# A change to a kernel

A Trainium2 kernel in Tile for eight cores. Each change is traced through the code before it is run; then its result is given, and at the end why.

## The inputs

From the reference program:

~~~python
D_MODEL = 1024
BATCH = 1
SEQ = 512
DEPTH = 1
CHUNK = 64
SUB_CHUNK = 16
HG_DK = 128
HG_HEADS = D_MODEL // HG_DK
HG_DV = D_MODEL // HG_HEADS
HG_FD = HG_HEADS * HG_DK
HG_DI = HG_HEADS * HG_DV
LB_TAIL_LOGIT = 2.0
GM_BLOCK = 128
GM_WIDTH = D_MODEL
GM_GROUPS = 8
GM_CG = GM_WIDTH // GM_GROUPS
D_FF = -(-8 * D_MODEL // (3 * 256)) * 256
IN_WIDTH = 2 * HG_FD + 2 * HG_DI + 2 * GM_WIDTH + 2 * D_MODEL
IN_SPLITS = (HG_FD, 2 * HG_FD, 2 * HG_FD + HG_DI, 2 * HG_FD + 2 * HG_DI,
             2 * HG_FD + 2 * HG_DI + GM_WIDTH, 2 * HG_FD + 2 * HG_DI + 2 * GM_WIDTH,
             2 * HG_FD + 2 * HG_DI + 2 * GM_WIDTH + D_MODEL)
DEEPNORM_ALPHA = (2.0 * DEPTH) ** 0.25
DEEPNORM_BETA = (8.0 * DEPTH) ** -0.25
LN_EPS = 1e-5
RMS_EPS = 1e-6
kernel_name = "hybrid_hgrn2_gmlp_deepnorm_adaln_block"
_first_inputs = setup_float32
_narrow_inputs = setup_float32
~~~

The reference program's inputs, by name, type and shape, before any split over the cores:

~~~text
x: bfloat16 [1, 512, 1024]
c: bfloat16 [1, 1024]
w_ada: bfloat16 [1, 1024, 6144]
b_ada: bfloat16 [1, 6144]
w_in: bfloat16 [1, 1024, 8192]
b_gate: bfloat16 [1, 2, 1024]
hgrn_lb_logits: bfloat16 [2, 1024]
hgrn_norm_w: bfloat16 [1, 128]
w_proj_a: bfloat16 [1, 1024, 1024]
gmlp_ln_w: bfloat16 [1, 1024]
gmlp_ln_b: bfloat16 [1, 1024]
gmlp_ws: bfloat16 [1, 8, 128, 128]
gmlp_bs: bfloat16 [1, 8, 128]
w_proj_b: bfloat16 [1, 1024, 1024]
w_out: bfloat16 [1, 1024, 1024]
ln1_w: bfloat16 [1, 1024]
ln1_b: bfloat16 [1, 1024]
w_ffn_in: bfloat16 [1, 1024, 5632]
w_ffn_out: bfloat16 [1, 2816, 1024]
ln2_w: bfloat16 [1, 1024]
ln2_b: bfloat16 [1, 1024]
~~~

## The kernel

This version passes the check below. Parts that the changes do not touch are left out, as marked.

~~~python
from concourse import mybir
import concourse.bass as bass
from concourse.masks import make_identity
BF = mybir.dt.bfloat16
F32 = mybir.dt.float32
OP = mybir.AluOpType
AF = mybir.ActivationFunctionType
ET = mybir.EngineType
AXES = ("core_a", "core_b", "hbm")
GROUPS = [list(range(8))]
ALPHA = 2.0 ** 0.25
LN_EPS = 1e-5
RMS_EPS = 1e-6
LN_HALF = -0.6931471805599453
def input_shard_spec():
    return {
        "x": (None, AXES, None),
        "c": (None, AXES),
        "w_ada": (None, AXES, None),
        "w_ffn_out": (None, AXES, None),
        "w_proj_a": (None, None, AXES),
        "w_proj_b": (None, None, AXES),
# ... lines 23 to 29 left out
def kernel(tc, ins, outs):
    nc = tc.nc
    out = outs[0]
    V, S, G, T = nc.vector, nc.scalar, nc.gpsimd, nc.tensor
    D = nc.sync
    KORD = [0, 4, 1, 5, 2, 6, 3, 7]
    with tc.sbuf_pool(name="sb", bufs=1) as sb, tc.psum_pool(name="ps", bufs=1) as pp:
        TAGS = {"uT": "B", "hu": "B", "h1": "R1", "sf": "R1", "hn": "R2", "lf": "R2", "cu": "R3", "hA": "R3", "yA": "R1", "kv": "K4", "gt": "K4", "grow": "R4", "g2row": "R4"}
        def t(shape, dt, name):
            if name in TAGS:
                return sb.tile(shape, dt, name=name, tag=TAGS[name], bufs=1)
            return sb.tile(shape, dt, name=name)
        def bank(tag, bufs, dt=F32, n=512):
            return pp.tile([128, n], dt, name=tag, tag=tag, bufs=bufs)
        def zb():
            return bank("z", 3)
        def tb_(dt=F32):
            return bank("t", 2, dt, 512 if dt == F32 else 1024)
        def hb():
            return bank("h", 2)
        def sbk():
            return bank("s", 1)
        def after(dma, what, why):
            tc.add_manual_dep(dma.ins, what.ins.name,
                              mybir.DependencyInfo(mybir.DependencyClass.Sync, mybir.DependencyReason.DATA),
                              reason=why)
            return dma
# ... lines 57 to 67 left out
        with tc.collective(replica_groups=GROUPS, shared_outs=[d[:] for d in dests], sems=16) as cc, \
# ... lines 69 to 72 left out
            def gate():
                ngate[0] += 1
                return G.memset(gates[:, ngate[0]:ngate[0] + 1], 0.0)
            def send(dst, src, kind="gather"):
                r = sems.pop()
                kw = dict(repeat="R p f -> S p R f") if kind == "gather" else dict(rearrange="R p S f -> S p R f")
                inc = cc.remote_dma_broadcast_einops(dst, src, remote_sem=r, **kw)
                cc.wait_inc(r, inc, acquire=[dst])
# ... lines 81 to 93 left out
            def load_sec(name, s):
                w[name] = t([128, 8, 128], BF, "w_" + name)
                return D.dma_start(out=w[name][:], in_=win[:, :, bass.ds(pid * 128 + s * 1024, 128)])
# ... lines 97 to 112 left out
            foldm = fold[:].rearrange("p a b -> p (a b)")
            def pe_warm(n, alloc=tb_):
                pw_ = alloc()
                for _ in range(n):
                    T.matmul(pw_[:], idb[:], warm[:], start=True, stop=True)
            def bn_parts(bsts, nm):
                mv = t([128, 2], F32, nm + "mv")
                V.bn_aggr(mv[:], bsts)
                V.scalar_tensor_tensor(mv[:, 1:2], mv[:, 0:1], mv[:, 0:1], mv[:, 1:2], OP.mult, OP.add)
                return mv[:]
            def fold_stats(parts, nm, fm=None):
                ps = tb_()
                fm = foldm if fm is None else fm
                for i, p in enumerate(parts):
                    T.matmul(ps[:, 0:2], fm, p, start=i == 0, stop=i == len(parts) - 1)
                var = t([128, 1], F32, nm + "var")
                V.tensor_scalar(var[:], ps[:, 0:1], ps[:, 0:1], ps[:, 1:2], OP.mult, OP.subtract)
                V.tensor_scalar(var[:], var[:], -1.0, LN_EPS, OP.mult, OP.add)
                rs = t([128, 1], F32, nm + "rs")
                G.tensor_tensor(rs[:], var[:], mhalf[:, 0:1], OP.pow)
                return ps[:, 0:1], rs[:]
            junk = t([128, 512], BF, "junk")
            junkd = t([128, 512], BF, "junkd")
            def transpose_send(xn, m, r, dst, nm):
# ... lines 137 to 142 left out
                for j in range(2):
                    pt = tb_(BF)
                    for b in range(2):
                        T.transpose(pt[:, b * 128:(b + 1) * 128], hx[:, (2 * j + b) * 128:(2 * j + b + 1) * 128], idb[:])
                    pts.append(pt)
                V.tensor_copy(xs[:, 0:256], pts[0][:, 0:256])
                send(dst[:, 0, :, :], xs[:, 0:256])
                S.copy(xs[:, 256:512], pts[1][:, 0:256])
                send(dst[:, 1, :, :], xs[:, 256:512])
            def modulate(g, sc, sh, u):
                for kp in range(8):
                    k = KORD[kp]
                    o = u[:, kp, :].rearrange("p (r t) -> p r t", r=8)
                    i = g[:, kp // 4, :, (kp % 4) * 64:(kp % 4) * 64 + 64]
                    if kp in (2, 6):
                        S.activation(o, i, AF.Identity, scale=sc[:, k:k + 1], bias=sh[:, k:k + 1])
                    else:
                        V.tensor_scalar(o, i, sc[:, k:k + 1], sh[:, k:k + 1], OP.mult, OP.add)
            mod = t([128, 48], F32, "mod")
            def mod_send(lo, hi, dst, nm, part=None, alloc=tb_):
                n = hi - lo
                pm = alloc()
                for j in range(lo, hi):
                    T.matmul(pm[:, j - lo:j - lo + 1], wada[:, j * 128:(j + 1) * 128], cond[:], start=True, stop=True)
                if dst is None:
                    V.tensor_copy(part, pm[:, 0:n])
                else:
                    part = t([128, n], F32, nm)
                    cp = (V.tensor_copy if lo == 0 else S.copy)(part[:], pm[:, 0:n])
                    send(dst[:], part[:])
                    return cp
            def mod_fin(lo, hi, src):
                V.tensor_reduce(mod[:, lo:hi], src.rearrange("p r n -> p n r"), mybir.AxisListType.X, OP.add)
                V.tensor_tensor(mod[:, lo:hi], mod[:, lo:hi], vecT[:, lo:hi], OP.add)
            csig = t([128, 1], F32, "csig")
            idb = t([128, 128], BF, "idb")
# ... lines 179 to 187 left out
            m0, r0 = fold_stats([xst[:]], "x")
            mod_send(0, 16, mp0a, "mp0")
            pe_warm(1, hb)
            transpose_send(xr, m0, r0, xg, "x")
            gx = gate()
            pe_warm(4, hb)
            foldq = t([128, 4, 32], F32, "foldq")
            V.tensor_tensor(foldq[:], fold[:, 0, 0:32].unsqueeze(1).to_broadcast([128, 4, 32]),
# ... lines 196 to 206 left out
            PP = t([128, 8, 5, 4], F32, "PP")
            V.memset(PP[:], 1.0)
            V.tensor_reduce(mod[:, 0:16], mp0a[:].rearrange("p r n -> p n r"), mybir.AxisListType.X, OP.add)
            vecT = t([128, 54], F32, "vecT")
            pv = tb_(BF)
            T.transpose(pv[:, 0:54], vec[0:54, :], idb[0:54, 0:54])
            V.tensor_copy(vecT[:], pv[:, 0:54])
            V.tensor_scalar(vecT[:, 8:16], vecT[:, 8:16], 1.0, None, OP.add)
            V.tensor_tensor(mod[:, 0:16], mod[:, 0:16], vecT[:, 0:16], OP.add)
            pe_warm(2, hb)
            xq = t([128, 2, 256], BF, "xq")
            after(load_sec("u", 4), gx, "x first")
            wiv = t([128, 8, 256], BF, "wiv")
# ... lines 220 to 222 left out
            for a in range(2):
                D.dma_start(out=xq[:, a, :], in_=ins["x"][0, a * 32:a * 32 + 32, :].rearrange("t (q d) -> q t d", q=4))
            ws = t([128, 128], BF, "ws")
            D.dma_start(out=ws[:], in_=ins["gmlp_ws"][0, 0, :, :])
# ... lines 227 to 236 left out
            def load_row(n):
                rows[n] = t([128, 256], BF, n)
                return D.dma_start(out=rows[n][:], in_=ins[n][0, :].rearrange("(q d) -> q d", q=4)
                            .unsqueeze(1).to_broadcast([4, 32, 256]))
# ... lines 241 to 251 left out
            sels = {}
            for lo, n in ((16, 24), (40, 48)):
                sels[lo] = t([48, 8, 128], BF, "sel%d" % lo)
                G.tensor_copy(sels[lo][0:n, :, :], idb[0:n, lo:lo + 8].unsqueeze(2).to_broadcast([n, 8, 128]))
            ax = t([128, 2, 256], F32, "ax")
            uT = t([128, 8, 512], BF, "uT")
            modulate(xg, mod[:, 8:16], mod[:, 0:8], uT)
# ... lines 259 to 271 left out
            lnw = vecT[:, 53:54]
            def proj_mm(z, wt, kps):
                for kp in kps:
                    T.matmul(z[:], wt[:, KORD[kp], :], uT[:, kp, :], start=kp == 0, stop=kp == 7)
            def proj(wt):
                z = zb()
                proj_mm(z, wt, range(8))
                return z
            zf = zb()
            zq = zb()
            proj_mm(zf, w["f"], range(0, 4))
            proj_mm(zq, w["q"], range(0, 4))
            proj_mm(zf, w["f"], range(4, 8))
            proj_mm(zq, w["q"], range(4, 8))
            sf = t([128, 512], F32, "sf")
            S.activation(sf[:], zf[:], AF.Sigmoid)
            S.preload_act_table_set("natural_log_exp_and_others")
            HF = [slice(0, 256), slice(256, 512)]
            cu = t([128, 512], F32, "cu")
            lf = t([128, 512], F32, "lf")
            kk = t([128, 512], BF, "kk")
            iL = t([128, 512], BF, "iL")
            thq = t([128, 512], BF, "thq")
            Lt = cu[:].rearrange("p (c i s) -> p c i s", c=8, i=4)[:, :, :, 15]
            def decay(h):
                V.tensor_tensor_scan(cu[:, HF[h]], rst[:], sf[:, HF[h]], 1.0, OP.max, OP.mult)
            V.tensor_scalar(sf[:], sf[:], omlb[:], lb[:], OP.mult, OP.add)
            decay(0)
            V.tensor_scalar(kk[:], sf[:], -1.0, 1.0, OP.mult, OP.add)
            for h in range(2):
                S.activation(lf[:, HF[h]], sf[:, HF[h]], AF.Ln)
            for h in range(2):
                V.tensor_tensor_scan(lf[:, HF[h]], rsm[:], lf[:, HF[h]], 0.0, OP.mult, OP.add)
                S.activation(iL[:, HF[h]], lf[:, HF[h]], AF.Exp, scale=-1.0)
            q = t([128, 512], BF, "q")
            kU = t([128, 512], BF, "kU")
            ql = t([128, 512], BF, "ql")
            qC = t([128, 512], BF, "qC")
            kvd = kv[:].rearrange("p i c (j s) -> p i c j s", j=4)
            def v4(tile, h):
                return tile[:, HF[h]].rearrange("p (c j s) -> p c j s", c=4, j=4)
            def kside(h):
                cs = slice(4 * h, 4 * h + 4)
                for i in range(4):
                    V.tensor_tensor(PP[:, cs, i + 1, 0:i + 1], PP[:, cs, i, 0:i + 1],
                                    Lt[:, cs, i:i + 1].to_broadcast([128, 4, i + 1]), OP.mult)
                    V.tensor_tensor(kvd[:, i, cs, i, :], v4(kk, h)[:, :, i, :], v4(iL, h)[:, :, i, :], OP.mult)
                for j in range(3):
                    G.tensor_tensor(kvd[:, 3, cs, j, :], kvd[:, j, cs, j, :],
                                    PP[:, cs, 3, j:j + 1].to_broadcast([128, 4, 16]), OP.mult)
            def qside(h):
                cs = slice(4 * h, 4 * h + 4)
                for i in (2, 1):
                    for j in range(i):
                        V.tensor_tensor(kvd[:, i, cs, j, :], kvd[:, j, cs, j, :],
                                        PP[:, cs, i, j:j + 1].to_broadcast([128, 4, 16]), OP.mult)
            def qpart(h):
                V.scalar_tensor_tensor(q[:, HF[h]], thq[:, HF[h]], 1.0, zq[:, HF[h]], OP.add, OP.mult)
                V.scalar_tensor_tensor(ql[:, HF[h]], q[:, HF[h]], 0.5, cu[:, HF[h]], OP.mult, OP.mult)
            def kUside(h):
                cs = slice(4 * h, 4 * h + 4)
                for j in range(4):
                    G.tensor_tensor(v4(kU, h)[:, :, j, :], kvd[:, j, cs, j, :],
                                    PP[:, cs, 4, j:j + 1].to_broadcast([128, 4, 16]), OP.mult)
            def qCside(h):
                V.tensor_tensor(v4(qC, h), v4(ql, h),
                                PP[:, 4 * h:4 * h + 4, 0:4, 0:1].to_broadcast([128, 4, 4, 16]), OP.mult)
            vtok = t([128, 4, 128], BF, "vtok")
            vg = t([128, 4, 128], BF, "vg")
            vst = t([128, 16], F32, "vst")
            ziv = []
            def iv(hh, aa=(0, 1)):
                if aa[0] == 0:
                    ziv.append((zb() if hh == 0 else hb())[:].rearrange("p (a n) -> p a n", a=2))
                for a in aa:
                    tt = hh * 2 + a
                    for kp in range(8):
                        T.matmul(ziv[hh][:, a, :], uT[:, kp, tt * 128:(tt + 1) * 128], wiv[:, KORD[kp], :],
                                 start=kp == 0, stop=kp == 7)
            psc = {}
            A = t([128, 4, 128], BF, "A")
            G.memset(A[:], 0.0)
            zer = t([128, 128], BF, "zer")
            G.memset(zer[:], 0.0)
            kUT = t([128, 4, 128], BF, "kUT")
            def scores(h):
                p = sbk()
                for c in range(4 * h, 4 * h + 4):
                    o = (c % 2) * 64
                    b = (c % 4) // 2
                    for i in range(4):
                        T.matmul(p[o:o + 64, b * 64 + 16 * i:b * 64 + 16 * i + 16], kv[:, i, c, :],
                                 ql[:, c * 64 + 16 * i:c * 64 + 16 * i + 16], start=True, stop=True)
                for o in (0, 64):
                    V.tensor_tensor(A[o:o + 64, 2 * h:2 * h + 2, o:o + 64],
                                    p[o:o + 64, 0:128].rearrange("p (b m) -> p b m", b=2),
                                    mask[o:o + 64, :].unsqueeze(1).to_broadcast([64, 2, 64]), OP.mult)
            def kU_T(h):
                pk = tb_(BF)
                for b in range(2):
                    T.transpose(pk[:, b * 128:(b + 1) * 128], kU[:, (2 * h + b) * 128:(2 * h + b + 1) * 128], idb[:])
                V.tensor_copy(kUT[:, 2 * h:2 * h + 2, :], pk[:, 0:256].rearrange("p (b n) -> p b n", b=2))
            Sb = [None] * 8
            Sf = [None] * 8
            Us = {}
            def states_mm(h):
                pe_, po_ = hb(), tb_()
                last = 4 if h == 0 else 3
                U = [(pe_ if i % 2 == 0 else po_)[:, (i // 2) * 128:(i // 2) * 128 + 128] for i in range(last)]
                Us[h] = U
                for i in range(last):
                    n = 4 * h + i
                    o = (n % 2) * 64
                    T.matmul(U[i], kUT[o:o + 64, n // 2, :], vtok[o:o + 64, n // 2, :],
                             start=True, stop=True)
            def states_chain(h, idx, ceng=None):
                U = Us[h]
                for i in idx:
                    n = 4 * h + i
                    Sf[n] = t([128, 128], F32, "Sf%d" % n)
                    Sb[n] = t([128, 128], BF, "Sb%d" % n)
                    if n == 0:
                        V.tensor_copy(Sf[0][:], U[0])
                    else:
                        V.scalar_tensor_tensor(Sf[n][:], Sf[n - 1][:], PP[:, n, 4, 0:1], U[i],
                                               OP.mult, OP.add)
                    if ceng is None:
                        G.tensor_copy(Sb[n][:], Sf[n][:])
                    else:
                        S.copy(Sb[n][:], Sf[n][:])
            pos = {}
            def outs_(h, mid=None):
                po = hb() if h == 0 else sbk()
                pos[h] = po
                for b in range(2):
                    reg = po[:, b * 128:b * 128 + 128]
                    T.matmul(reg, A[:, 2 * h + b, :], vtok[:, 2 * h + b, :], start=True, stop=False)
                    if mid and b == 1:
                        mid()
                    for c in range(4 * h + 2 * b, 4 * h + 2 * b + 2):
                        o = (c % 2) * 64
                        T.matmul(reg[o:o + 64, :], qC[:, c * 64:(c + 1) * 64], Sb[c - 1][:] if c else zer[:],
                                 start=False, stop=True)
            oss = t([128, 4], F32, "oss")
            orr = t([128, 4], F32, "orr")
            on = t([128, 512], BF, "on")
            og = t([128, 512], BF, "og")
            gate_t = t([128, 512], BF, "gate_t")
            def rms_sq(h):
                for b in range(2):
                    S.activation(junk[:, 0:128], pos[h][:, b * 128:(b + 1) * 128], AF.Square,
                                 accum_out=oss[:, 2 * h + b:2 * h + b + 1])
            def rms_pow(h):
                s2 = slice(2 * h, 2 * h + 2)
                V.tensor_scalar(oss[:, s2], oss[:, s2], 1.0 / 128.0, RMS_EPS, OP.mult, OP.add)
                G.tensor_tensor(orr[:, s2], oss[:, s2], mhalf[:, 0:2], OP.pow)
            def rms_on(h):
                for b in range(2):
                    n = 2 * h + b
                    V.tensor_scalar(on[:, n * 128:(n + 1) * 128], pos[h][:, b * 128:(b + 1) * 128],
                                    orr[:, n:n + 1], None, OP.mult)
            def og_send(h, mid=None):
                pot = tb_(BF)
                for b in range(2):
                    if mid and b == 1:
                        mid()
                    T.transpose(pot[:, b * 128:(b + 1) * 128], on[:, (2 * h + b) * 128:(2 * h + b + 1) * 128], idb[:])
                V.scalar_tensor_tensor(og[:, HF[h]], pot[:, 0:256], nwh[:], gate_t[:, HF[h]], OP.mult, OP.mult)
                send(ogall[:, h, :, :], og[:, HF[h]])
            zu = proj(w["u"])
            S.activation(dum[:, 2:3], lnh[:], AF.Gelu)
            kside(0)
            qside(0)
            kUside(0)
            decay(1)
            G.memset(ws[0:64, 64:128], 0.0)
            def gelu_v(hh, mid=None):
                S.copy(vtok[:, hh * 2:hh * 2 + 2, :], ziv[hh][:, :, 0:128])
                if mid:
                    mid()
                for tt in (2 * hh, 2 * hh + 1):
                    S.activation(vg[:, tt, :], ziv[hh][:, tt % 2, 128:256], AF.Gelu, accum_out=vst[:, tt:tt + 1])
                    last = S.activation(junk[:, 0:128], vg[:, tt, :], AF.Square, accum_out=vst[:, 4 + tt:5 + tt])
                return last
            def row_parts(lo, n, f, alloc=tb_):
                pmt = alloc()
                T.transpose(pmt[0:n, 0:128], mod[:, 0:n], idf[:])
                modT = t([48, 128], BF, "modT%d" % lo)
                V.tensor_scalar(modT[0:n, :], pmt[0:n, 0:128], f, None, OP.mult)
                return modT
            def row_half(row, modT, lo, n, h, alloc=tb_, copy=True):
                pg = alloc()
                for b in range(4):
                    T.matmul(pg[:, b * 128:(b + 1) * 128], sels[lo][0:n, h * 4 + b, :], modT[0:n, :],
                             start=True, stop=True)
                if copy:
                    S.copy(row[:, h * 512:(h + 1) * 512], pg[:])
                return pg
            iv(0)
            iv(1, (0,))
            kside(1)
            kUside(1)
            kU_T(0)
            iv(1, (1,))
            def thq_():
                for h in range(2):
                    S.activation(thq[:, HF[h]], zq[:, HF[h]], AF.Tanh, scale=0.5)
            gelu_v(0, thq_)
            qpart(0)
            states_mm(0)
            scores(0)
            pw = sbk()
            mod_send(16, 24, None, "mp1", vst[:, 8:16], lambda: pw)
            states_chain(0, (0,))
            qCside(0)
            states_chain(0, (1,))
            kU_T(1)
            zg = zb()
            proj_mm(zg, w["g"], range(0, 2))
            gvl = gelu_v(1)
            send(mva[:], vst[:])
            states_mm(1)
            states_chain(0, (2,), 1)
            qside(1)
            states_chain(0, (3,), 1)
            ug = t([128, 512], BF, "ug")
            S.activation(ug[:], zu[:], AF.Gelu)
            G.tensor_scalar(ax[:], xq[:], ALPHA, None, OP.mult)
            qpart(1)
            pw = tb_(BF)
            T.transpose(pw[:, 0:128], ws[:], idb[:])
            wsT = t([128, 128], BF, "wsT")
            S.copy(wsT[:], pw[:, 0:128])
            proj_mm(zg, w["g"], range(2, 4))
            outs_(0)
            states_chain(1, (0,), 1)
            scores(1)
            pb = sbk()
            T.matmul(pb[:, 0:128], lnb_b[:], wsT[:], start=True, stop=False)
            T.matmul(pb[:, 0:128], ones1[:], bs_b[:], start=False, stop=True)
            hB = t([128, 128], F32, "hB")
            S.copy(hB[:], pb[:, 0:128])
            vt = t([128, 8], F32, "vt")
            V.tensor_reduce(vt[:], mva[:, :, 0:8].rearrange("p r n -> p n r"), mybir.AxisListType.X, OP.add)
            qCside(1)
            V.tensor_scalar(vt[:], vt[:], 1.0 / 1024.0, None, OP.mult)
            proj_mm(zg, w["g"], range(4, 8))
            rms_sq(0)
            rms_pow(0)
            states_chain(1, (1,), 1)
            vm2 = t([128, 4], F32, "vm2")
            V.tensor_tensor(vm2[:], vt[:, 0:4], vt[:, 0:4], OP.mult)
            states_chain(1, (2,), 1)
            V.tensor_tensor(vm2[:], vt[:, 4:8], vm2[:], OP.subtract)
            V.tensor_reduce(mod[:, 16:24], mva[:, :, 8:16].rearrange("p r n -> p n r"), mybir.AxisListType.X, OP.add)
            vrs = t([128, 4], F32, "vrs")
            V.tensor_scalar(vm2[:], vm2[:], LN_EPS, None, OP.add)
            G.tensor_tensor(vrs[:], vm2[:], mhalf[:], OP.pow)
            V.tensor_tensor(mod[:, 16:24], mod[:, 16:24], vecT[:, 16:24], OP.add)
            thg = t([128, 512], BF, "thg")
            S.activation(thg[:], zg[:], AF.Tanh, scale=0.5)
            zga = zb()
            outs_(1, lambda: proj_mm(zga, w["ga"], range(0, 1)))
            rms_sq(1)
            proj_mm(zga, w["ga"], range(1, 3))
            rms_on(0)
            V.scalar_tensor_tensor(gate_t[:], thg[:], 1.0, zg[:], OP.add, OP.mult)
            vmr = t([128, 4], F32, "vmr")
            V.scalar_tensor_tensor(vmr[:], vt[:, 0:4], -1.0, vrs[:], OP.mult, OP.mult)
            rms_pow(1)
            og_send(0)
            modT16 = row_parts(16, 24, 0.5)
            proj_mm(zga, w["ga"], range(3, 6))
            vn = t([128, 4, 128], BF, "vn")
            psv = hb()
            for tt in range(4):
                S.activation(vn[:, tt, :], vg[:, tt, :], AF.Identity, scale=vrs[:, tt:tt + 1], bias=vmr[:, tt:tt + 1])
            rms_on(1)
            def sv(tt):
                T.matmul(psv[:, tt * 128:(tt + 1) * 128], vn[:, tt, :], wsT[:], start=True, stop=True)
            sv(0)
            proj_mm(zga, w["ga"], range(6, 7))
            sv(1)
            proj_mm(zga, w["ga"], range(7, 8))
            zgb = zb()
            t1 = t([128, 4, 128], BF, "t1")
            gm = t([128, 512], BF, "gm")
            def t1_(h):
                V.scalar_tensor_tensor(t1[:, 2 * h:2 * h + 2, :],
                                       psv[:, HF[h]].rearrange("p (a n) -> p a n", a=2), lnw,
                                       hB[:].unsqueeze(1).to_broadcast([128, 2, 128]), OP.mult, OP.add)
            def gm_(h):
                r = V.tensor_tensor(gm[:, HF[h]], t1[:, 2 * h:2 * h + 2, :].rearrange("p a n -> p (a n)"),
                                    ug[:, HF[h]], OP.mult)
                send(gmall[:, h, :, :], gm[:, HF[h]])
                return r
            og_send(1, lambda: proj_mm(zgb, w["gb"], range(0, 1)))
            sv(2)
            sv(3)
            t1_(0)
            gm_(0)
            t1_(1)
            gmi = gm_(1)
            g1row = t([128, 1024], BF, "grow")
            row_half(g1row, modT16, 16, 24, 0)
            proj_mm(zgb, w["gb"], range(1, 3))
            row_half(g1row, modT16, 16, 24, 1)
            ga = t([128, 512], BF, "ga")
            S.activation(ga[:], zga[:], AF.Tanh, scale=0.5, bias=bgh[:, 0:1])
            proj_mm(zgb, w["gb"], range(3, 8))
            gb = t([128, 512], BF, "gb")
            S.activation(gb[:], zgb[:], AF.Tanh, scale=0.5, bias=bgh[:, 1:2])
            S.activation(dum[:, 1:2], mhalf[:, 0:1], AF.Sqrt, scale=-1.0)
            epsb = t([128, 1], F32, "epsb")
            G.memset(epsb[:], LN_EPS)
            wout = t([128, 8, 1024], BF, "wout")
            wov = ins["w_out"][0, :, :].rearrange("(k p) n -> p k n", p=128)
            after(D.dma_start(out=wpb[:, 4:8, :], in_=wpv[:, 4:8, :]), gvl, "exchange first")
            for lo, hi in ((0, 1), (1, 2), (2, 3), (3, 5), (5, 7), (7, 8)):
                d = D.dma_start(out=wout[:, lo:hi, :], in_=wov[:, lo:hi, :])
                if lo == 3:
                    after(d, gmi, "exchange first")
            def scale_wout(k, e=V):
                e.tensor_tensor(wout[:, k, :], wout[:, k, :], g1row[:], OP.mult)
            pya = zb()
            ta = t([128, 512], BF, "ta")
            tb = t([128, 512], BF, "tb")
            tm = t([128, 8, 64], BF, "tm")
            tmf = tm[:].rearrange("p a b -> p (a b)")
            for k in range(4):
                scale_wout(k)
            for k in (4, 5, 6):
                scale_wout(k, G)
            for h in range(2):
                for k in range(8):
                    T.matmul(pya[:, HF[h]], wpa[:, k, :], ogall[:, h, k, :], start=k == 0, stop=k == 7)
            V.scalar_tensor_tensor(ta[:], ga[:], 1.0, pya[:], OP.add, OP.mult)
            pybs = [hb(), zb()]
            for h in range(2):
                for k in range(8):
                    T.matmul(pybs[h][:, 0:256], wpb[:, k, :], gmall[:, h, k, :], start=k == 0, stop=k == 7)
                V.scalar_tensor_tensor(tb[:, HF[h]], gb[:, HF[h]], 1.0, pybs[h][:, 0:256], OP.add, OP.mult)
                tmi = V.tensor_tensor(tmf[:, HF[h]], ta[:, HF[h]], tb[:, HF[h]], OP.add)
            send(tr[:], tm[:], "a2a")
            scale_wout(7)
            wfi = ins["w_ffn_in"][0, :, :].rearrange("(k p) n -> p k n", p=128)
            wa = t([128, 8, 352], BF, "wa")
            wb = t([128, 8, 352], BF, "wb")
            load_row("ln1_w")
            load_row("ln1_b")
            wfo = t([128, 3, 1024], BF, "wfo")
            after(D.dma_start(out=wada[:, 3072:6144], in_=ins["w_ada"][0, :, 3072:6144]), tmi, "mix first")
            D.dma_start(out=wa[:], in_=wfi[:, :, bass.ds(pid * 352, 352)])
            QS = [slice(q * 32, q * 32 + 32) for q in range(4)]
            QC = [slice(q * 256, q * 256 + 256) for q in range(4)]
            def fold_mm(part, fm):
                ps = tb_()
                T.matmul(ps[:, 0:2], fm, part, start=True, stop=True)
                return ps
            def fold_var(ps, nm, root=True):
                var = t([128, 1], F32, nm + "var")
                V.tensor_scalar(var[:], ps[:, 0:1], ps[:, 0:1], ps[:, 1:2], OP.mult, OP.subtract)
                if root:
                    sd = t([128, 1], F32, nm + "sd")
                    S.activation(sd[:], var[:], AF.Sqrt, scale=-1.0, bias=epsb[:])
                    return sd
                V.tensor_scalar(var[:], var[:], -1.0, LN_EPS, OP.mult, OP.add)
                rs = t([128, 1], F32, nm + "rs")
                G.tensor_tensor(rs[:], var[:], mhalf[:, 0:1], OP.pow)
                return rs[:]
            def rcp(sd):
                V.reciprocal(sd[:], sd[:])
                return sd[:]
            pmx = [zb(), hb()]
            for a in range(2):
                T.matmul(pmx[a][:, 0:256], idf[:], ax[:, a, :], start=True, stop=False)
            pe_warm(2, sbk)
            for a in range(2):
                for k in (0, 1, 2, 3, 4, 5, 7, 6):
                    for q in range(4):
                        T.matmul(pmx[a][QS[q], 0:256], tr[:, k, a * 32:a * 32 + 32], wout[:, k, QC[q]],
                                 start=False, stop=k == 6)
            hbn = t([128, 2, 6], F32, "hbn")
            hA = t([128, 2, 256], F32, "hA")
            hn = t([128, 2, 256], F32, "hn")
            hst = t([128, 2, 2], F32, "hst")
            mv = [t([128, 2], F32, "mv%d" % a) for a in range(2)]
            f1 = [None, None]
            r1 = [None, None]
            def bn_a(a, src):
                V.bn_stats(hbn[:, a, :], src)
            def bn_b(a):
                V.bn_aggr(mv[a][:], hbn[:, a:a + 1, :])
            def bn_c(a):
                V.scalar_tensor_tensor(mv[a][:, 1:2], mv[a][:, 0:1], mv[a][:, 0:1], mv[a][:, 1:2], OP.mult, OP.add)
            def ln1_a(a):
                V.scalar_tensor_tensor(hA[:, a, :], pmx[a][:, 0:256], f1[a][:, 0:1], rows["ln1_w"][:],
                                       OP.subtract, OP.mult)
            def ln1_b(a):
                V.scalar_tensor_tensor(hn[:, a, :], hA[:, a, :], r1[a], rows["ln1_b"][:], OP.mult, OP.add,
                                       accum_out=hst[:, a, 0:1])
                S.activation(junk[:, 0:256], hn[:, a, :], AF.Square, accum_out=hst[:, a, 1:2])
            bn_a(0, pmx[0][:, 0:256])
            bn_b(0)
            bn_c(0)
# ... lines 677 to 681 left out
            bn_c(1)
            mp2i = mod_send(24, 48, mp2a, "mp2", alloc=sbk)
            f1[1] = fold_mm(mv[1][:], foldqm[:])
            after(D.dma_start(out=wb[:], in_=wfi[:, :, bass.ds(pid * 352 + 2816, 352)]), mp2i, "exchange first")
# ... lines 686 to 691 left out
            r2 = [fold_var(f2[0], "h2a"), None]
            pe_warm(5, sbk)
            ln1_b(1)
            hx = t([128, 2, 256], BF, "hx")
            hs = t([128, 2, 256], BF, "hs")
            def u2_x(a):
                V.tensor_scalar(hx[:, a, :], hn[:, a, :], f2[a][:, 0:1], rcp(r2[a]), OP.subtract, OP.mult)
                pt = tb_(BF)
                for b in range(2):
                    T.transpose(pt[:, b * 128:(b + 1) * 128], hx[:, a, b * 128:(b + 1) * 128], idb[:])
                return pt
            def scale_wfo(m, e=V):
                n = 128 if m < 2 else 96
                e.tensor_tensor(wfo[0:n, m, :], wfo[0:n, m, :], g2row[0:n, :], OP.mult)
            pt = u2_x(0)
            f2[1] = fold_mm(hst[:, 1, :], foldqs)
            mod_fin(24, 48, mp2a[:])
            hsi = S.copy(hs[:, 0, :], pt[:, 0:256])
            send(hg[:, 0, :, :], hs[:, 0, :])
            after(D.dma_start(out=wfo[:, 0, :], in_=ins["w_ffn_out"][0, 0:128, :]), hsi, "exchange first")
            r2[1] = fold_var(f2[1], "h2b")
            pe_warm(3, sbk)
            pt = u2_x(1)
            hsi = V.tensor_copy(hs[:, 1, :], pt[:, 0:256])
# ... lines 716 to 719 left out
            load_row("ln2_b")
            modT40 = row_parts(40, 48, 1.0, zb)
            pe_warm(2, sbk)
            g2row = t([128, 1024], BF, "g2row")
            pg2 = row_half(g2row, modT40, 40, 48, 0, zb, False)
            ha = t([128, 2, 256], F32, "ha")
            G.tensor_scalar(ha[:], hn[:], ALPHA, None, OP.mult)
            hu = t([128, 2, 8, 256], BF, "hu")
            gt = t([128, 2, 3, 256], BF, "gt")
            fp = t([128, 2, 8, 256], BF, "fp")
            def modulate2(a):
                for k in range(8):
                    o = hu[:, a, k, :].rearrange("p (r t) -> p r t", r=8)
                    i = hg[:, a, :, (k % 2) * 128 + (k // 2) * 32:(k % 2) * 128 + (k // 2) * 32 + 32]
                    if k in (2, 4, 7):
                        S.activation(o, i, AF.Identity, scale=mod[:, 32 + k:33 + k], bias=mod[:, 24 + k:25 + k])
                    else:
                        V.tensor_scalar(o, i, mod[:, 32 + k:33 + k], mod[:, 24 + k:25 + k], OP.mult, OP.add)
            def in_mm(pz, wt, a, m, k):
                n = 128 if m < 2 else 96
                T.matmul(pz[0:n, 0:256], wt[:, k, m * 128:m * 128 + n], hu[:, a, k, :], start=k == 0, stop=k == 7)
            def in_act(a, m, acc):
                n = 128 if m < 2 else 96
                sl = sb.tile([128, 256], BF, name="sl", bufs=2)
                S.activation(sl[0:n, :], acc[0][0:n, 0:256], AF.Silu)
                V.tensor_tensor(gt[0:n, a, m, :], acc[1][0:n, 0:256], sl[0:n, :], OP.mult)
            def ffn_in(a, m, mid=None):
                acc = (zb(), hb() if m < 2 else sbk())
                for i, wt in enumerate((wa, wb)):
                    for k in range(8):
                        in_mm(acc[i], wt, a, m, k)
                    if mid and i == 0:
                        mid()
                in_act(a, m, acc)
            def ffo(pf, a, s, ms):
                for m in ms:
                    n = 128 if m < 2 else 96
                    for q in range(4):
                        T.matmul(pf[QS[q], (s % 2) * 256:(s % 2) * 256 + 256],
                                 gt[0:n, a, m, s * 32:s * 32 + 32], wfo[0:n, m, QC[q]], start=m == 0, stop=m == 2)
            def ffn_out(a):
                banks = [zb(), hb(), zb(), hb()]
                for ms in ((0, 1), (2,)):
                    for i in range(4):
                        ffo(banks[i], a, 2 * i, ms)
                for i in range(4):
                    ffo(banks[i], a, 2 * i + 1, (0, 1, 2))
                    eng = V.tensor_copy if i % 2 == 0 else S.copy
                    last = eng(fp[:, a, 2 * i:2 * i + 2, :], banks[i][:].rearrange("p (a n) -> p a n", a=2))
                send(fr[:, a, :, :], fp[:, a, :, :], "a2a")
                return last
            yA = t([128, 2, 256], F32, "yA")
            yo = t([128, 2, 256], BF, "yo")
            psF = [None, None]
            fs = t([128, 256], F32, "fs")
            def fin_sum_v(j):
                c = slice(j * 128, j * 128 + 128)
                V.tensor_reduce(fs[:, c], fr[:, 0, :, c].rearrange("p r n -> p n r"), mybir.AxisListType.X, OP.add)
            def fin_stats_v():
                V.tensor_tensor(fs[:], fs[:], ha[:, 0, :], OP.add)
                psF[0] = fs
                bn_a(0, fs[:])
                bn_b(0)
                bn_c(0)
            def fin_sum(a, alloc, n):
                psF[a] = alloc()
                T.matmul(psF[a][:, 0:256], idf[:], ha[:, a, :], start=True, stop=False)
                pe_warm(n, hb)
                for r in range(8):
                    T.matmul(psF[a][:, 0:256], idb[:], fr[:, a, r, :], start=False, stop=r == 7)
                bn_a(a, psF[a][:, 0:256])
                bn_b(a)
                bn_c(a)
            def fin_norm(a):
                f3 = fold_mm(mv[a][:], foldqm[:])
                r3 = fold_var(f3, "y%d" % a, a == 1)
                V.scalar_tensor_tensor(yA[:, a, :], psF[a][:, 0:256], f3[:, 0:1], rows["ln2_w"][:], OP.subtract, OP.mult)
                V.scalar_tensor_tensor(yo[:, a, :], yA[:, a, :], rcp(r3) if a else r3, rows["ln2_b"][:], OP.mult, OP.add)
                send(fin[:, a, :, :], yo[:, a, :])
            def store(a, gate_on=None):
                for q in range(4):
                    d = D.dma_start(out=out[0, :, QC[q]].rearrange("(r a t) d -> a t r d", r=8, a=2)[a],
                                    in_=fin[QS[q], a, :, :])
                    if gate_on is not None and q == 0:
                        after(d, gate_on, "exchange first")
            modulate2(0)
            S.copy(g2row[:, 0:512], pg2[:])
            S.activation(dum[:, 3:4], lnh[:], AF.Silu)
            acc0 = (zb(), hb())
            acc1 = (zb(), hb())
            for k in range(8):
                for m, acc in enumerate((acc0, acc1)):
# ... lines 812 to 828 left out
            fin_stats_v()
            last = ffn_out(1)
            S.activation(dum[:, 0:1], mhalf[:, 0:1], AF.Sqrt, scale=-1.0)
            fin_norm(0)
            store(0, last)
            fin_sum(1, zb, 4)
            fin_norm(1)
            store(1)
~~~

## The check

Each version is built for the chip and then run in the instruction-level simulator with its race detector on. The run must end, and the outputs must be finite and agree with the reference within bounds. A version can fail by a data race, a semaphore race, a deadlock, NaN or inf, wrong values, a read of memory that it has not written, or a refusal by the build. The simulator fills memory that was never written with NaN and refuses most reads of bytes that still belong to an earlier tile. Tile gives a tile its slot at its first write; tiles of one tag take their slots in the order in which the code first writes them, while other ready work may be reordered; a deadlock over slots is found when the kernel is built.

## Change 1, to the kernel above

~~~diff
--- before.py
+++ after.py
@@ -325,9 +325,11 @@
                     for j in range(i):
                         V.tensor_tensor(kvd[:, i, cs, j, :], kvd[:, j, cs, j, :],
                                         PP[:, cs, i, j:j + 1].to_broadcast([128, 4, 16]), OP.mult)
-            def qpart(h):
-                V.scalar_tensor_tensor(q[:, HF[h]], thq[:, HF[h]], 1.0, zq[:, HF[h]], OP.add, OP.mult)
-                V.scalar_tensor_tensor(ql[:, HF[h]], q[:, HF[h]], 0.5, cu[:, HF[h]], OP.mult, OP.mult)
+            def qpart(h, which=(0, 1)):
+                if which in (0, (0, 1)):
+                    V.scalar_tensor_tensor(q[:, HF[h]], thq[:, HF[h]], 1.0, zq[:, HF[h]], OP.add, OP.mult)
+                if which in (1, (0, 1)):
+                    V.scalar_tensor_tensor(ql[:, HF[h]], q[:, HF[h]], 0.5, cu[:, HF[h]], OP.mult, OP.mult)
             def kUside(h):
                 cs = slice(4 * h, 4 * h + 4)
                 for j in range(4):
@@ -354,37 +356,46 @@
             zer = t([128, 128], BF, "zer")
             G.memset(zer[:], 0.0)
             kUT = t([128, 4, 128], BF, "kUT")
-            def scores(h):
-                p = sbk()
+            def scores(h, m=True):
+                p = psc[h] = sbk()
                 for c in range(4 * h, 4 * h + 4):
                     o = (c % 2) * 64
                     b = (c % 4) // 2
                     for i in range(4):
                         T.matmul(p[o:o + 64, b * 64 + 16 * i:b * 64 + 16 * i + 16], kv[:, i, c, :],
                                  ql[:, c * 64 + 16 * i:c * 64 + 16 * i + 16], start=True, stop=True)
+                if m:
+                    scores_mask(h)
+            def scores_mask(h):
+                p = psc[h]
                 for o in (0, 64):
                     V.tensor_tensor(A[o:o + 64, 2 * h:2 * h + 2, o:o + 64],
                                     p[o:o + 64, 0:128].rearrange("p (b m) -> p b m", b=2),
                                     mask[o:o + 64, :].unsqueeze(1).to_broadcast([64, 2, 64]), OP.mult)
-            def kU_T(h):
-                pk = tb_(BF)
+            pks = {}
+            def kU_T(h, c=True):
+                pk = pks[h] = tb_(BF)
                 for b in range(2):
                     T.transpose(pk[:, b * 128:(b + 1) * 128], kU[:, (2 * h + b) * 128:(2 * h + b + 1) * 128], idb[:])
+                if c:
+                    kU_Tc(h)
+            def kU_Tc(h):
+                pk = pks[h]
                 V.tensor_copy(kUT[:, 2 * h:2 * h + 2, :], pk[:, 0:256].rearrange("p (b n) -> p b n", b=2))
             Sb = [None] * 8
             Sf = [None] * 8
             Us = {}
             def states_mm(h):
-                pe_, po_ = hb(), tb_()
+                pu = hb()
                 last = 4 if h == 0 else 3
-                U = [(pe_ if i % 2 == 0 else po_)[:, (i // 2) * 128:(i // 2) * 128 + 128] for i in range(last)]
+                U = [pu[:, i * 128:i * 128 + 128] for i in range(last)]
                 Us[h] = U
                 for i in range(last):
                     n = 4 * h + i
                     o = (n % 2) * 64
                     T.matmul(U[i], kUT[o:o + 64, n // 2, :], vtok[o:o + 64, n // 2, :],
                              start=True, stop=True)
-            def states_chain(h, idx, ceng=None):
+            def states_chain(h, idx):
                 U = Us[h]
                 for i in idx:
                     n = 4 * h + i
@@ -395,10 +406,7 @@
                     else:
                         V.scalar_tensor_tensor(Sf[n][:], Sf[n - 1][:], PP[:, n, 4, 0:1], U[i],
                                                OP.mult, OP.add)
-                    if ceng is None:
-                        G.tensor_copy(Sb[n][:], Sf[n][:])
-                    else:
-                        S.copy(Sb[n][:], Sf[n][:])
+                    S.copy(Sb[n][:], Sf[n][:])
             pos = {}
             def outs_(h, mid=None):
                 po = hb() if h == 0 else sbk()
@@ -471,6 +479,7 @@
             iv(1, (0,))
             kside(1)
             kUside(1)
+            qside(1)
             kU_T(0)
             iv(1, (1,))
             def thq_():
@@ -479,33 +488,33 @@
             gelu_v(0, thq_)
             qpart(0)
             states_mm(0)
-            scores(0)
-            pw = sbk()
-            mod_send(16, 24, None, "mp1", vst[:, 8:16], lambda: pw)
-            states_chain(0, (0,))
-            qCside(0)
-            states_chain(0, (1,))
-            kU_T(1)
-            zg = zb()
-            proj_mm(zg, w["g"], range(0, 2))
+            scores(0, False)
+            mod_send(16, 24, None, "mp1", vst[:, 8:16])
             gvl = gelu_v(1)
             send(mva[:], vst[:])
+            states_chain(0, (0,))
+            qpart(1, 0)
+            scores_mask(0)
+            kU_T(1, False)
+            zg = zb()
+            proj_mm(zg, w["g"], range(0, 4))
+            qpart(1, 1)
+            scores(1, False)
+            states_chain(0, (1,))
+            kU_Tc(1)
             states_mm(1)
-            states_chain(0, (2,), 1)
-            qside(1)
-            states_chain(0, (3,), 1)
-            ug = t([128, 512], BF, "ug")
-            S.activation(ug[:], zu[:], AF.Gelu)
-            G.tensor_scalar(ax[:], xq[:], ALPHA, None, OP.mult)
-            qpart(1)
+            qCside(0)
+            states_chain(0, (2, 3))
+            scores_mask(1)
             pw = tb_(BF)
             T.transpose(pw[:, 0:128], ws[:], idb[:])
             wsT = t([128, 128], BF, "wsT")
             S.copy(wsT[:], pw[:, 0:128])
-            proj_mm(zg, w["g"], range(2, 4))
+            G.tensor_scalar(ax[:], xq[:], ALPHA, None, OP.mult)
+            ug = t([128, 512], BF, "ug")
+            S.activation(ug[:], zu[:], AF.Gelu)
             outs_(0)
-            states_chain(1, (0,), 1)
-            scores(1)
+            states_chain(1, (0,))
             pb = sbk()
             T.matmul(pb[:, 0:128], lnb_b[:], wsT[:], start=True, stop=False)
             T.matmul(pb[:, 0:128], ones1[:], bs_b[:], start=False, stop=True)
@@ -518,10 +527,10 @@
             proj_mm(zg, w["g"], range(4, 8))
             rms_sq(0)
             rms_pow(0)
-            states_chain(1, (1,), 1)
+            states_chain(1, (1,))
             vm2 = t([128, 4], F32, "vm2")
             V.tensor_tensor(vm2[:], vt[:, 0:4], vt[:, 0:4], OP.mult)
-            states_chain(1, (2,), 1)
+            states_chain(1, (2,))
             V.tensor_tensor(vm2[:], vt[:, 4:8], vm2[:], OP.subtract)
             V.tensor_reduce(mod[:, 16:24], mva[:, :, 8:16].rearrange("p r n -> p n r"), mybir.AxisListType.X, OP.add)
             vrs = t([128, 4], F32, "vrs")
@@ -587,9 +596,9 @@
             wout = t([128, 8, 1024], BF, "wout")
             wov = ins["w_out"][0, :, :].rearrange("(k p) n -> p k n", p=128)
             after(D.dma_start(out=wpb[:, 4:8, :], in_=wpv[:, 4:8, :]), gvl, "exchange first")
-            for lo, hi in ((0, 1), (1, 2), (2, 3), (3, 5), (5, 7), (7, 8)):
-                d = D.dma_start(out=wout[:, lo:hi, :], in_=wov[:, lo:hi, :])
-                if lo == 3:
+            for k in range(8):
+                d = D.dma_start(out=wout[:, k, :], in_=wov[:, k, :])
+                if k == 4:
                     after(d, gmi, "exchange first")
             def scale_wout(k, e=V):
                 e.tensor_tensor(wout[:, k, :], wout[:, k, :], g1row[:], OP.mult)
@@ -600,20 +609,21 @@
             tmf = tm[:].rearrange("p a b -> p (a b)")
             for k in range(4):
                 scale_wout(k)
-            for k in (4, 5, 6):
-                scale_wout(k, G)
             for h in range(2):
                 for k in range(8):
                     T.matmul(pya[:, HF[h]], wpa[:, k, :], ogall[:, h, k, :], start=k == 0, stop=k == 7)
             V.scalar_tensor_tensor(ta[:], ga[:], 1.0, pya[:], OP.add, OP.mult)
             pybs = [hb(), zb()]
+            scale_wout(4)
+            scale_wout(5, G)
             for h in range(2):
                 for k in range(8):
                     T.matmul(pybs[h][:, 0:256], wpb[:, k, :], gmall[:, h, k, :], start=k == 0, stop=k == 7)
                 V.scalar_tensor_tensor(tb[:, HF[h]], gb[:, HF[h]], 1.0, pybs[h][:, 0:256], OP.add, OP.mult)
                 tmi = V.tensor_tensor(tmf[:, HF[h]], ta[:, HF[h]], tb[:, HF[h]], OP.add)
             send(tr[:], tm[:], "a2a")
-            scale_wout(7)
+            for k in (6, 7):
+                scale_wout(k)
             wfi = ins["w_ffn_in"][0, :, :].rearrange("(k p) n -> p k n", p=128)
             wa = t([128, 8, 352], BF, "wa")
             wb = t([128, 8, 352], BF, "wb")
@@ -647,10 +657,10 @@
                 T.matmul(pmx[a][:, 0:256], idf[:], ax[:, a, :], start=True, stop=False)
             pe_warm(2, sbk)
             for a in range(2):
-                for k in (0, 1, 2, 3, 4, 5, 7, 6):
+                for k in range(8):
                     for q in range(4):
                         T.matmul(pmx[a][QS[q], 0:256], tr[:, k, a * 32:a * 32 + 32], wout[:, k, QC[q]],
-                                 start=False, stop=k == 6)
+                                 start=False, stop=k == 7)
             hbn = t([128, 2, 6], F32, "hbn")
             hA = t([128, 2, 256], F32, "hA")
             hn = t([128, 2, 256], F32, "hn")
~~~

### Trace

1. The hunks in order.
- `qpart(h, which=...)` splits the `q` and `ql` writes, which read `zq` (tag z) and `cu`.
- `scores` gains `m` and stores its bank in `psc` (tag s, 1 buffer). `scores_mask` writes `A`.
- `kU_T` gains `c` and stores its bank in `pks` (tag t, 2 buffers). `kU_Tc` writes `kUT`.
- `states_mm` takes one bank `pu = hb()` instead of `hb()` and `tb_()`. All U slices lie in it.
- `states_chain` loses `ceng`; the `Sb` copy is always on ScalarE.
- `qside(1)` moves up, before `kU_T(0)`.
- The middle sequence is reordered: `mod_send(16, 24, ...)` draws from tag t, and `zg` comes later in two pieces instead of three.
- The `wout` loads become eight DMAs, gated at k == 4.
- `scale_wout` order and engines change.
- The `pmx` loop runs k in order and stops at 7.

2. `qpart`: does each call run the right half? `which=0` is in `(0, (0, 1))` and not in `(1, (0, 1))`. `which=1` matches only the second test. The default tuple is in both. `qpart(0)` writes both; `qpart(1, 0)` and `qpart(1, 1)` write `q` and then `ql` for half 1. `ql` half 1 is written before `scores(1, False)` reads it. `thq` for both halves comes from `thq_` inside `gelu_v(0, thq_)`, earlier still. Closed.

3. Tag s, one buffer. First writes in order: `scores(0, False)`, `scores(1, False)`, `pb`, then `outs_(1)`. The second needs the first released, and its last reader `scores_mask(0)` is written before `scores(1, False)`. `pb` needs `scores_mask(1)`, written before `outs_(0)`. `outs_(1)` needs `S.copy(hB[:], pb[:, 0:128])`, also earlier. The old `pw = sbk()` is gone from this chain. No cycle here.

4. Tag t, two buffers: `pk` of `kU_T(0)`, `pm` of `mod_send`, `pk` of `kU_T(1, False)`, then `pw`. The first is read by `kU_Tc(0)` at once and `pm` by `V.tensor_copy(part, ...)`. `kU_Tc(1)` stands before `pw`. `part` is `vst[:, 8:16]`, filled before `send(mva[:], vst[:])`; columns 0:8 are filled by both `gelu_v` calls, the second just before the send. Closed.

5. Tag h, two buffers: `ziv[1]`, U of half 0, U of half 1, `po` of `outs_(0)`, `psv`. U(1) needs `ziv[1]` released, and `gelu_v(1)` precedes it. `po` needs U(0) released; `states_chain(0, (0,))`, `(1,)` and `(2, 3)` all precede `outs_(0)`. `psv` needs U(1) released, and `states_chain(1, (2,))` precedes it. No deadlock.

6. Tag z, three buffers: `zf`, `zq`, `zu`, `ziv[0]`, `zg`, `zga`. `ziv[0]` can take the slot of `zf` after the Sigmoid. `zg` comes after `gelu_v(0)` has read `ziv[0]`. `zga` comes after `ug` has read `zu`. Closed.

7. `states_mm`: is one bank for all four products the same as two? Size first: `pu[:, i * 128:i * 128 + 128]`, i = 0..3, ends at column 512, exactly 2 KiB of fp32, so it fits. Each product has `start=True, stop=True`, so a cleared bit in a neighbouring slice harms no later accumulation.

8. Now the operands. `o = (n % 2) * 64`, and the matmul is `T.matmul(U[i], kUT[o:o + 64, n // 2, :], vtok[o:o + 64, n // 2, :], ...)`. For h = 0:
- i = 0, n = 0, o = 0: contraction rows 0–63, output columns 0:128 of `pu`.
- i = 1, n = 1, o = 64: rows 64–127, columns 128:256.
- i = 2, n = 2, o = 0: rows 0–63, columns 256:384.
- i = 3, n = 3, o = 64: rows 64–127, columns 384:512.

For h = 1, i = 0..2 and n = 4, 5, 6, so o = 0, 64, 0. Every output covers all 128 partitions, hence all four quadrants.

9. These are two different row tiles of the array, alternating, with outputs in one bank and the same quadrants. Before, `(pe_ if i % 2 == 0 else po_)` placed o = 0 in the h bank and o = 64 in the t bank, so each row tile had its own bank. The new line removes precisely that separation.

10. Does anything order products i = 0 and i = 1? Both are on TensorE, adjacent, with no wait between them. The Trainium skill's TensorE page says that matmuls on distinct row groups run concurrently, starting about 4 ns apart, and that start and end follow program order. That is not one finishing before the next starts writing. The Trainium skill's PSUM page says that different row tiles may not access one PSUM bank at the same time, that software must synchronise them, and that two such writes of one tiling mode into one bank × quadrant raise the collision error. The columns being disjoint does not help, because the conflict goes by bank and quadrant.

11. Could Tile insert the order? Its same-bank dependency between two TensorE instructions gives queue order only, which suffices except across row tiles; giving each row tile its own PSUM tile avoids the conflict. `states_mm` gives both the one tile `pu`. No `after(...)` or read by another engine stands between the four matmuls, so the conflict holds on every schedule that keeps them adjacent.

12. Is the collision also in the other multi-tile writers? `scores` uses all 128 rows of `kv` and splits by output partitions, so those are column tiles, which may share a bank on disjoint partitions. The `pmx` loop also splits by `QS[q]` with all 128 rows. Neither is a row-tile case.

13. Remaining places. `qside(1)` reads `kvd[:, j, cs, j, :]` and `PP` columns written by `kside(1)`, two lines earlier. `outs_(0)` reads `Sb[0..2]` and `qC` half 0, both written before it; `outs_(1)` reads `Sb[3..6]`, written by `states_chain(0, (2, 3))` and half 1's three calls. `states_mm(1)` follows `kU_Tc(1)` and `gelu_v(1)`. GpSimd now has fewer operands, all in SBUF; ScalarE copies SBUF to SBUF, which is legal.

14. `wout`: eight loads cover k = 0..7. Scalings cover 0–3, 4, 5, then 6 and 7, each once and before the `pmx` products in program order. `stop=k == 7` matches the last trip of `range(8)`. Closed.

15. Weighing. Slots, write-before-read and shapes close. The one fault is `pu` in `states_mm`: matmuls on rows 0–63 and 64–127 write one bank across all quadrants with no wait between, first met at n = 0 and n = 1. It should be reported as a PSUM bank conflict, ahead of any wrong values. The doubt left is whether the detector flags two writes from TensorE itself. The forecast is a data race.

Verdict before the run: it fails with a data race (chance of passing: 21 in 100).

### Result

The version failed with a data race.

~~~text
concourse.bass_interp.WorkerRaceCondition: Worker process crashed during simulation: 1 (exit code 1), 2 (exit code 1), 3 (exit code 1), 4 (exit code 1), 5 (exit code 1), 6 (exit code 1), 7 (exit code 1), 8 (exit code 1)
Worker 1 raised bass_rust.PsumBankConflict: PSUM bank conflict (core 0): PE WRITE(h_443) and the earlier PE WRITE(h_443) both use PSUM bank 2, partitions 0-31, and nothing orders them: the earlier instruction is PE instruction #175 and engine PE is only synchronized with PE instructions through #157. PSUM collision: two Tensor Engine matmuls from different row tiles (stationary operands at SBUF partitions 0 and 64, tiling mode 64x128) write the same PSUM bank quadrant (partitions 0-127 and 0-127) without ordering. The PE array runs different row tiles of one tiling mode concurrently; on trn2 t [cut]
Prior Instruction I-444 :  PE Matmult wait:S[Activation_88]>=14 out=[dt.float32@h_443_set:[[512, 128], [1, 128]]] in=[dt.bfloat16@vtok_335_set:[[512, 64], [1, 128]], dt.bfloat16@kUT_342_set:[[512, 64], [1, 128]]] start_tensor_calc=True stop_tensor_calc=True tile_size=(64, 128) tile_position=(0, 0) ldweights=False  layer=timed_kernel
Current Instruction I-445 :  PE Matmult out=[dt.float32@h_443_set+128:[[512, 128], [1, 128]]] in=[dt.bfloat16@vtok_335_set+32768:[[512, 64], [1, 128]], dt.bfloat16@kUT_342_set+32768:[[512, 64], [1, 128]]] start_tensor_calc=True stop_tensor_calc=True tile_size=(64, 128) tile_position=(64, 0) ldweights=False  layer=timed_kernel
Prior Instruction Traceback:
File "kernel.py", line 490, in kernel
states_mm(0)
File "kernel.py", line 396, in states_mm
T.matmul(U[i], kUT[o:o + 64, n // 2, :], vtok[o:o + 64, n // 2, :],
~~~

## Trying a fix

Steps 9 to 11 found this fault. I-444 and I-445 are products i = 0 and i = 1 of `states_mm(0)`: row tiles 0 and 64, tiling mode 64x128, both in `h_443`, bank 2. Each row tile needs its own bank again, in both halves.

~~~diff
--- before.py
+++ after.py
@@ -387,7 +387,7 @@
             Us = {}
             def states_mm(h):
-                pu = hb()
+                pe_, po_ = hb(), tb_()
                 last = 4 if h == 0 else 3
-                U = [pu[:, i * 128:i * 128 + 128] for i in range(last)]
+                U = [(pe_ if i % 2 == 0 else po_)[:, (i // 2) * 128:(i // 2) * 128 + 128] for i in range(last)]
                 Us[h] = U
                 for i in range(last):
~~~

Rows 0-63 write only the h bank and rows 64-127 only the t bank. Tag t, two buffers, now runs pk(0), po(0), pm, pk(1), po(1), pw. While po(0) is held, pm, pk(1) and po(1) pass through the other slot, each freed by an earlier copy; pw takes po(0)'s slot after `states_chain(0, (2, 3))`. PSUM stays at eight banks. The tighter tag and a fault not yet reached are the risks. Chance of passing: 88 in 100.

The patched version passed the check.

The run confirms that the patched version builds and ends within bounds; it was not run on a chip. The patch cures the fault and adds no wait between the products. It gives up the change's single bank per half and takes a tag t buffer for each half; the rest of the change stays. "each freed by an earlier copy" is false of po(1): `states_chain(1, (1,))` reads it last, by a `V.scalar_tensor_tensor`, after `pw`. No other printed place needs mending.

## Why change 1 failed

The rule is the one in the Trainium skill's PSUM page: different row tiles of one tiling mode may not write one bank quadrant unordered, disjoint columns included. Before the change `pe_ if i % 2 == 0 else po_` protected these lines, since the parity of `i` equals that of `n`.

A chip would be harmed: that page reports error 1004 for such writes on trn2 at four or more fp32 columns, and these have 128.

The trace in hindsight. Steps 8 to 11 decide it, and they hold. The doubt left in step 15, whether the detector flags two writes from TensorE itself, is settled: it does. The slot order of step 4 describes the failing version; the patched version adds a tag t bank in each half, and its build finished, so the longer chain closes too. The failing run does not test step 14 or most of step 13, since it stopped at `states_mm(0)`; the patched version keeps the lines they discuss and passed.

To carry over. When a change merges PSUM tiles written by matmuls with K below 128, list each stationary operand's start partition beside its output bank and quadrants: products of one tiling mode from different row tiles that share an output quadrant, with no wait or explicit drain between them, need separate banks, even with disjoint columns.
